# Down projection: the fourth right-hand Winograd sum moved from the vector engine to an accumulating DMA, with new signs, counts and weight-slot release rules

A Trainium2 kernel in raw Bass, reviewed for correctness before it was run.

## The reference

~~~python
import jax, jax.numpy as jnp
from jax import lax
import numpy as np
D_MODEL = 2048
BATCH = 1
SEQ = 256
DEPTH = 1
CHUNK = 64
Q_BLOCK = 128
MEM_LEN = 256
EPS = 1e-6
CONV_WIDTH = 1024
SHORT_CONV_K = 3
DIFF_HEADS = 8
DIFF_QK_DIM = 64
DIFF_V_DIM = 2 * DIFF_QK_DIM
DIFF_QK_WIDTH = DIFF_HEADS * 2 * DIFF_QK_DIM
DIFF_WIDTH = DIFF_HEADS * DIFF_V_DIM
CROSS_HEADS = 4
CROSS_HEAD_DIM = 256
CROSS_WIDTH = CROSS_HEADS * CROSS_HEAD_DIM
N_BRANCH = 3
D_FF = 5632
FFN_CONV_K = 3
IN_SPLITS = (CONV_WIDTH, CONV_WIDTH, CONV_WIDTH, DIFF_QK_WIDTH, DIFF_QK_WIDTH, DIFF_WIDTH, CROSS_WIDTH)
IN_WIDTH = sum(IN_SPLITS)
IN_OFFSETS = tuple(int(o) for o in np.cumsum(IN_SPLITS)[:-1])
kernel_name = "hybrid_gated_conv_diffattn_memxattn_block"
def rmsnorm(x, g):
    xf = x.astype(jnp.float32)
    y = xf * lax.rsqrt(jnp.mean(xf * xf, axis=-1, keepdims=True) + EPS)
    return (y * g.astype(jnp.float32)).astype(x.dtype)
def causal_dwconv(u, w):
    k = w.shape[0]
    return lax.conv_general_dilated(
        u, w[:, None, :].astype(u.dtype), window_strides=(1,), padding=[(k - 1, 0)],
        dimension_numbers=("NWC", "WIO", "NWC"), feature_group_count=u.shape[-1])
def short_conv_mixer(b, c, v, conv_w):
    return b * causal_dwconv(c * v, conv_w)
def diff_attention(q, k, v, lq1, lk1, lq2, lk2, g_sub, lambda_init):
    bsz, seq = q.shape[0], q.shape[1]
    n_blocks = seq // Q_BLOCK
    lam = (jnp.exp(jnp.sum(lq1.astype(jnp.float32) * lk1.astype(jnp.float32)))
           - jnp.exp(jnp.sum(lq2.astype(jnp.float32) * lk2.astype(jnp.float32)))
           + lambda_init)
    qh = q.transpose(0, 2, 3, 1, 4)
    kh = k.transpose(0, 2, 3, 1, 4)
    vh = v.transpose(0, 2, 1, 3)
    q_blocks = jnp.moveaxis(
        qh.reshape(bsz, DIFF_HEADS, 2, n_blocks, Q_BLOCK, DIFF_QK_DIM), 3, 0)
    key_chunk = jnp.arange(seq, dtype=jnp.int32) // CHUNK
    scale = DIFF_QK_DIM ** -0.5
    def block(args):
        qb, start = args
        s = jnp.einsum("bhcqd,bhckd->bhcqk", qb, kh,
                       preferred_element_type=jnp.float32) * scale
        q_chunk = (start + jnp.arange(Q_BLOCK, dtype=jnp.int32)) // CHUNK
        mask = key_chunk[None, :] <= q_chunk[:, None]
        p = jax.nn.softmax(jnp.where(mask, s, -jnp.inf), axis=-1)
        a = p[:, :, 0] - lam * p[:, :, 1]
        return jnp.einsum("bhqk,bhkd->bhqd", a.astype(vh.dtype), vh)
    starts = jnp.arange(n_blocks, dtype=jnp.int32) * Q_BLOCK
    o = lax.map(block, (q_blocks, starts))
    o = o.transpose(1, 0, 3, 2, 4).reshape(bsz, seq, DIFF_HEADS, DIFF_V_DIM)
    o = rmsnorm(o, g_sub) * (1.0 - lambda_init)
    return o.reshape(bsz, seq, DIFF_WIDTH)
def memory_cross_attention(q, mem_n, w_kv):
    bsz, seq = q.shape[0], q.shape[1]
    kv = mem_n @ w_kv
    k, v = jnp.split(kv, 2, axis=-1)
    k = k.reshape(bsz, -1, CROSS_HEADS, CROSS_HEAD_DIM)
    v = v.reshape(bsz, -1, CROSS_HEADS, CROSS_HEAD_DIM)
    s = jnp.einsum("bqhd,bkhd->bhqk", q, k, preferred_element_type=jnp.float32) * CROSS_HEAD_DIM ** -0.5
    p = jax.nn.softmax(s, axis=-1)
    o = jnp.einsum("bhqk,bkhd->bqhd", p.astype(v.dtype), v)
    return o.reshape(bsz, seq, CROSS_WIDTH)
def setup_inputs(seed: int = 0) -> dict:
    key = jax.random.key(seed)
    ks = jax.random.split(key, 26)
    def nrm(k, shape, scale):
        return jax.random.normal(k, shape, jnp.float32) * scale
    def gain(k, shape):
        return 1.0 + 0.05 * jax.random.normal(k, shape, jnp.float32)
    L, D = DEPTH, D_MODEL
    return {
        "x": nrm(ks[0], (BATCH, SEQ, D), 1.0),
        "mem": nrm(ks[1], (BATCH, MEM_LEN, D), 1.0),
        "g_mix_pre": gain(ks[2], (L, D)),
        "w_in": nrm(ks[3], (L, D, IN_WIDTH), D ** -0.5),
        "w_gate": nrm(ks[4], (L, D, N_BRANCH * D), D ** -0.5),
        "b_gate": nrm(ks[5], (L, N_BRANCH * D), 0.02),
        "conv_w": nrm(ks[6], (L, SHORT_CONV_K, CONV_WIDTH), SHORT_CONV_K ** -0.5),
        "w_conv_out": nrm(ks[7], (L, CONV_WIDTH, D), CONV_WIDTH ** -0.5),
        "lambda_q1": nrm(ks[8], (L, DIFF_QK_DIM), 0.1),
        "lambda_k1": nrm(ks[9], (L, DIFF_QK_DIM), 0.1),
        "lambda_q2": nrm(ks[10], (L, DIFF_QK_DIM), 0.1),
        "lambda_k2": nrm(ks[11], (L, DIFF_QK_DIM), 0.1),
        "g_diff_sub": gain(ks[12], (L, DIFF_V_DIM)),
        "w_diff_out": nrm(ks[13], (L, DIFF_WIDTH, D), DIFF_WIDTH ** -0.5),
        "g_mem": gain(ks[14], (L, D)),
        "w_mem_kv": nrm(ks[15], (L, D, 2 * CROSS_WIDTH), D ** -0.5),
        "w_cross_out": nrm(ks[16], (L, CROSS_WIDTH, D), CROSS_WIDTH ** -0.5),
        "w_o": nrm(ks[17], (L, D, D), D ** -0.5),
        "g_mix_post": gain(ks[18], (L, D)),
        "g_ffn_pre": gain(ks[19], (L, D)),
        "w_up": nrm(ks[20], (L, D, 2 * D_FF), D ** -0.5),
        "ffn_conv_w": nrm(ks[21], (L, FFN_CONV_K, 2 * D_FF), FFN_CONV_K ** -0.5),
        "w_down": nrm(ks[22], (L, D_FF, D), D_FF ** -0.5),
        "g_ffn_post": gain(ks[23], (L, D)),
    }
def reference(x, mem, g_mix_pre, w_in, w_gate, b_gate, conv_w, w_conv_out,
              lambda_q1, lambda_k1, lambda_q2, lambda_k2, g_diff_sub, w_diff_out,
              g_mem, w_mem_kv, w_cross_out, w_o, g_mix_post,
              g_ffn_pre, w_up, ffn_conv_w, w_down, g_ffn_post):
    bsz, seq = x.shape[0], x.shape[1]
    for l in range(DEPTH):
        lambda_init = 0.8 - 0.6 * float(np.exp(-0.3 * l))
        h = rmsnorm(x, g_mix_pre[l])
        proj = h @ w_in[l]
        cb, cc, cv, dq, dk, dv, xq = jnp.split(proj, IN_OFFSETS, axis=-1)
        y_conv = short_conv_mixer(cb, cc, cv, conv_w[l]) @ w_conv_out[l]
        y_diff = diff_attention(
            dq.reshape(bsz, seq, DIFF_HEADS, 2, DIFF_QK_DIM),
            dk.reshape(bsz, seq, DIFF_HEADS, 2, DIFF_QK_DIM),
            dv.reshape(bsz, seq, DIFF_HEADS, DIFF_V_DIM),
            lambda_q1[l], lambda_k1[l], lambda_q2[l], lambda_k2[l],
            g_diff_sub[l], lambda_init) @ w_diff_out[l]
        y_cross = memory_cross_attention(
            xq.reshape(bsz, seq, CROSS_HEADS, CROSS_HEAD_DIM),
            rmsnorm(mem, g_mem[l]), w_mem_kv[l]) @ w_cross_out[l]
        gates = jax.nn.sigmoid(h @ w_gate[l] + b_gate[l])
        g_a, g_b, g_c = jnp.split(gates, N_BRANCH, axis=-1)
        merged = g_a * y_conv + g_b * y_diff + g_c * y_cross
        x = x + rmsnorm(merged @ w_o[l], g_mix_post[l])
        h = rmsnorm(x, g_ffn_pre[l])
        u = causal_dwconv(h @ w_up[l], ffn_conv_w[l])
        gate, val = jnp.split(u, 2, axis=-1)
        x = x + rmsnorm((jax.nn.silu(gate) * val) @ w_down[l], g_ffn_post[l])
    return x
_drawn_inputs = setup_inputs
def setup_inputs(seed=0):
    import zlib
    import numpy as np
    out = dict(_drawn_inputs(seed))
    spreads = {}
    factors = {'b_gate': 8.0, 'lambda_k1': 8.0, 'lambda_q2': 8.0, 'g_mem': 8.0}
    for name, (base, spread) in spreads.items():
        noise = np.random.default_rng([zlib.crc32(name.encode()), seed]).standard_normal(out[name].shape)
        drawn = base * np.exp(spread * noise) if base else spread * noise
        out[name] = __import__('jax').numpy.asarray(drawn.astype(out[name].dtype))
    for name, factor in factors.items():
        out[name] = (out[name] * factor).astype(out[name].dtype)
    return out
~~~

## The kernel before

This version passed the check below.

Parts that the change does not touch are left out, as marked.

~~~python
from contextlib import ExitStack
import concourse.bass as bass
from concourse import mybir
F32 = mybir.dt.float32
F32R = mybir.dt.float32r
ALU = mybir.AluOpType
ACT = mybir.ActivationFunctionType
AX = mybir.AxisListType
P = 128
NT = 2
TOK = NT * P
CW = 512
BPC = CW // P
KB = 2
RING = 4
EPS = 1e-6
LAMBDA_INIT = 0.8 - 0.6 * 1.0
AHEAD = 1
MID = [(0, 0), (0, 1), (0, 2), (0, 3), (1, 0), (1, 1), (1, 2), (1, 3)]
SQ = 32
WARM = 6
PLAIN = 1
QUADS = (3, 4)
def build_block_kernel(nc, x, mem, g_mix_pre, w_in, w_gate, b_gate, conv_w, w_conv_out,
# ... lines 25 to 27 left out
    D = x.shape[2]
    CONV = conv_w.shape[2]
    FF = w_down.shape[1]
    CROSS = w_cross_out.shape[1]
    DIFF = w_diff_out.shape[1]
    DH, DQK = 8, 64
    CH, CHD = 4, CROSS // 4
    DK = D // P
    HK = CONV // P
    FK = FF // P
    NCH = D // CW
    NUP = FF // CW
    GATE_OF = (0, 2, 1)
# ... lines 41 to 45 left out
    NP = len(proj)
    turned = [p for p in proj if p[0] in ("mk", "xq", "cv", "cb", "dq", "dk")]
    TI = {p: k for k, p in enumerate(turned)}
    X_COPY = [8, 13, 18, 23]
    X_LOAD = [8, 11, 14, 17]
    CROSS_STEP = 7
    T_MERGE = len(turned)
    CONVS = [p for p in turned if p[0] in ("cv", "cb")]
    R_MERGE = len(CONVS)
    MOVED = 16 * (P // SQ) ** 2
    CB = DK // KB
    OB = HK // KB
    DB = FK // KB
    DBV = -(-DB // RING) * RING
    SB = CB + OB
    N_BR = NP * CB
    N_O = N_BR + 3 * NCH * SB
    N_UP = N_O + NCH * CB
    N_DN = N_UP + 2 * NUP * CB
    E_BR = NP // 2
    E_O = E_BR + 3 * NCH
    E_UP = E_O + NCH // 2
    E_DN = E_UP + NUP
    with ExitStack() as ctx:
        def sem(name):
            return ctx.enter_context(nc.semaphore(name))
        K = 1024
        base = -(-nc.sbuf_base // 32) * 32
        CONST, CONST_SIZE = 48 * K, 3 * K + 512
        RA = CONST + CONST_SIZE
        RB = RA + 32 * K
        RD = RB + 32 * K
        RC = RD + 76 * K
        ctx.enter_context(nc.sbuf_tensor("arena", [P, (RC + 16 * K) // 4], F32))
# ... lines 80 to 94 left out
        NV = 2 * DK + 3 * HK + 1
# ... lines 96 to 202 left out
        S_AT = ((RA + 24 * K, RA + 28 * K), (RA + 4 * K, RA + 12 * K), (RB + 88 * K, RB + 92 * K), (RB + 96 * K, RB + 100 * K))
# ... lines 204 to 209 left out
        PS = ctx.enter_context(nc.psum_tensor("PS", [P, 8, CW], F32))
        ACC = [PS[:, 0:2, :], PS[:, 2:4, :]]
        MID_T = [PS[:, 4 + p % 4, :].rearrange("p (b t) -> p b t", t=P) for p in range(len(MID))]
        TURN = PS[:, 4:6, :].rearrange("p b (c t) -> p (b c) t", t=TOK)
        SCORE = PS[:, 6:8, :]
        SCORE_T = PS[:, 6:8, :].rearrange("p b (c t) -> p (b c) t", t=TOK)
# ... lines 216 to 243 left out
        x_scores, x_top, x_exp, x_norm, x_inv = (sem(n) for n in ("x_scores", "x_top", "x_exp", "x_norm", "x_inv"))
        x_pT, x_pT_in, x_oT, x_hi, x_lo, x_max = (sem(n) for n in ("x_pT", "x_pT_in", "x_oT", "x_hi", "x_lo", "x_max"))
        d_qk, d_scores, d_mask, d_max, d_top, d_exp = (sem(n) for n in ("d_qk", "d_scores", "d_mask", "d_max", "d_top", "d_exp"))
        d_inv, d_scaled, d_a, d_a_in, d_aT, d_o = (sem(n) for n in ("d_inv", "d_scaled", "d_a", "d_a_in", "d_aT", "d_o"))
        d_o_in = sem("d_o_in")
        d_sq, d_ms, d_r, d_on, d_oT, d_hi, d_lo = (sem(n) for n in ("d_sq", "d_ms", "d_r", "d_on", "d_oT", "d_hi", "d_lo"))
        gate_ready, gated_sum, mix_hi = (sem(n) for n in ("gate_ready", "gated_sum", "mix_hi"))
        first_tile, mix_last = sem("first_tile"), sem("mix_last")
        mid_turned, mid_hi, mid_lo = (sem(n) for n in ("mid_turned", "mid_hi", "mid_lo"))
        up_out, up_turned, up_conv = (sem(n) for n in ("up_out", "up_squares", "up_conv"))
        up_in = [sem("up_in_gate"), sem("up_in_value")]
        mix_sq, mix_sum, x_new, h2_sq = (sem(n) for n in ("mix_sq", "mix_sum", "x_new", "h2_sq"))
        silu_done, prod_done, act_hi_done, act_lo_done = (sem(n) for n in ("silu_done", "prod_done", "act_hi_done", "act_lo_done"))
        down_first = sem("down_first")
        s_sums, s_hi_done, s_ready = sem("s_sums"), sem("s_hi_done"), sem("s_ready")
        b_sums, q_copied, folds, added = (sem(n) for n in ("b_sums", "q_copied", "folds", "added"))
        down_sq, down_y, down_sum, out_ready, out_stored = (sem(n) for n in ("down_sq", "down_y", "down_sum", "out_ready", "out_stored"))
        block = ctx.enter_context(nc.Block())
        def cols(w, k0, c0):
            return w[0, k0 * P:(k0 + KB) * P, bass.ds(c0, CW)].rearrange("(c p) n -> p c n", p=P)
        mix_order = ([(0, i) for i in range(CB - KB)] + [(1, i) for i in range(CB - KB)]
                     + [(c, i) for c in range(2) for i in range(CB - KB, CB)])
        def mix_block(c, i):
            return mix_order[CB * c + i] if c < 2 else (c, i)
        def gate_slot(j):
            return gate_conv[:, bass.ds(BPC * j, BPC), :]
        def value_slot(j):
            return value_conv[:, bass.ds(BPC * j, BPC), :]
        def gate_block(j, b):
            return gate_conv[:, bass.ds(BPC * j + b, 1), :].rearrange("p a t -> p (a t)")
        def value_block(j, b):
            return value_conv[:, bass.ds(BPC * j + b, 1), :].rearrange("p a t -> p (a t)")
        PRE = ([(0, i) for i in range(6, 18)], [(2, i) for i in range(8, 12)])
        INNER = (([(1, i) for i in range(6, 10)], [(0, 20), (0, 21), (1, 10), (1, 11)], [(1, i) for i in range(14, 18)]),
                 ([(3, i) for i in range(8, 12)], [(2, i) for i in range(12, 16)], [(3, i) for i in range(12, 16)],
                  [(2, 16), (2, 17), (3, 16), (3, 17)]))
        BETWEEN = (([(0, 18), (0, 19)], [(1, 12), (1, 13)], []), ([], [], [], []))
        POST = ([(1, i) for i in range(18, 22)], [(2, i) for i in range(18, 22)] + [(3, i) for i in range(18, 22)])
        FIRST = {(0, 6), (1, 6), (2, 8), (3, 8)}
        G_UNITS = 11
        unit, at_group = {}, {}
        loads, freed = [], {}
        u = dve_at = 0
        for p in range(2):
            for b in PRE[p]:
                unit[b] = u
                loads.append(b)
                freed[b] = (dve_at, 0, u + 1)
                u, dve_at = u + 1, dve_at + 1
            for f in range(QUADS[p]):
                g = QUADS[0] * p + f
                at_group[p, f] = u
                b11, b12, b21, b22 = (2 * p, 2 * f), (2 * p + 1, 2 * f), (2 * p, 2 * f + 1), (2 * p + 1, 2 * f + 1)
                s1, s4, s7, s9 = INNER[p][f]
                loads += [b11, b12, s1, b22, s4, s7, b21, s9]
                for b, place, du in ((s1, 2, 1), (s4, 7, 4), (b22, 9, 6), (s7, 10, 7), (b21, 12, 8), (s9, 13, 9)):
                    freed[b] = (dve_at + place, 0, u + du + 1)
                freed[b11], freed[b12] = (dve_at + 1, 1, 4 * g + 1), (dve_at + 3, 1, 4 * g + 2)
                for b, du in ((s1, 1), (s4, 4), (s7, 7), (s9, 9)):
                    unit[b] = u + du
                u, dve_at = u + G_UNITS, dve_at + 15
                for b in BETWEEN[p][f]:
                    unit[b] = u
                    loads.append(b)
                    freed[b] = (dve_at, 0, u + 1)
                    u, dve_at = u + 1, dve_at + 1
            for b in POST[p]:
                unit[b] = u
                loads.append(b)
                freed[b] = (dve_at, 0, u + 1)
                u, dve_at = u + 1, dve_at + 1
        UNITS = u
        raw_slot, landed_at, before = {}, {}, {}
        held, filled = [None] * RING, [0] * RING
        for k, b in enumerate(loads):
            r = k if k < RING else min(range(RING), key=lambda r: freed[held[r]][0])
            before[b] = (0, k - RING + 1) if k < RING else freed[held[r]][1:]
            held[r] = b
            filled[r] += 1
            raw_slot[b], landed_at[b] = r, 4 * N_DN + 16 * filled[r]
        assert sorted(loads) == [(c, i) for c in range(NCH) for i in range(DB)]
        def last_group(p):
# ... lines 326 to 332 left out
        def _(sp):
            def load(n, i, w, k0, c0):
                if isinstance(n, int) and RING <= n + i < RING + PLAIN:
                    sp.wait_ge(block_done, n + i - RING + 1)
                elif not isinstance(n, int) or n + i >= RING:
                    sp.wait_ge(lo_ready, n + i - RING + 1)
                    if not isinstance(n, int):
                        sp.sem_inc(stream_pace, 1)
                sp.dma_start(raw[i % RING][:], cols(w, k0, c0)).then_inc(raw_in[i % RING], 16)
            def mem_columns(c0, c1, landed):
                sp.dma_start(mem_sb[:, :, c0:c1], mem[0, :, c0:c1].rearrange("(t p) n -> p t n", p=P)).then_inc(landed, 16)
            def constants():
                for dst, src in ((vec_rows[0:DK, :], g_mix_pre[0].rearrange("(b p) -> b p", p=P)),
# ... lines 346 to 474 left out
                            sp.sem_inc(stream_pace, 1)
                for m in range(P // SQ):
                    sp.dma_start(up_moved[half][SQ * m:SQ * (m + 1), a, :, :].rearrange("p q n -> p (q n)"),
                                 up_stage[half][SQ * a:SQ * (a + 1), m, :, :, :].rearrange("p b t n -> p (b t n)")).then_inc(up_in[half], 16)
            def up_step(j, jp):
                for half in range(2):
                    for i in range(CB):
                        load(N_UP + 2 * CB * j, half * CB + i, w_up, i * KB, half * FF + j * CW)
                        if jp is not None and i < P // SQ:
                            move_squares(jp, half, i)
            up_step(0, None)
            up_step(1, 0)
            with sp.Fori(2, NUP) as j:
                up_step(j, j - 1)
            for k, (c, i) in enumerate(loads):
                by_sum, count = before[c, i]
                if by_sum:
                    sp.wait_ge(b_sums, count)
                else:
                    sp.wait_ge(lo_ready, N_DN + count)
                r = raw_slot[c, i]
                sp.dma_start(raw[r][:], cols(w_down, i * KB, c * CW)).then_inc(raw_in[r], 16)
                if k < P // SQ:
                    move_squares(NUP - 1, 0, k)
                elif 6 <= k < 6 + P // SQ:
                    move_squares(NUP - 1, 1, k - 6)
                if k == 5:
                    sp.wait_ge(block_done, N_DN)
                    sp.dma_start(g_last[:], g_ffn_post[0, :].partition_broadcast(P)).then_inc(glast_in, 16)
            for t in range(NT):
                for g in range(NCH):
                    sp.wait_ge(out_ready, NCH * t + g + 1)
                    sp.dma_start(out[0, t * P:(t + 1) * P, g * CW:(g + 1) * CW],
                                 y_down[:, t, g * CW:(g + 1) * CW]).then_inc(out_stored, 16)
            sp.wait_ge(out_stored, 16 * NT * NCH)
        @block.gpsimd
        def _(pool):
            nc.gpsimd.memset(ident[:], 0.0).then_inc(zero_ready, 1)
            nc.gpsimd.memset(minus_half[:], -0.5).then_inc(zero_ready, 1)
            pool.wait_ge(zero_ready, 2)
            nc.gpsimd.affine_select(out=ident[:], in_=ident[:], compare_op=ALU.not_equal, fill=1.0, base=0,
                                    pattern=[[-1, P]], channel_multiplier=1).then_inc(ident_ready, 1)
            rms_count = [0]
            def rms(dst, sums, width, n=NT):
                nc.gpsimd.tensor_scalar(mean_sq[:, 0:n], sums, 1.0 / width, EPS, ALU.mult, ALU.add).then_inc(rms_mean, 1)
                rms_count[0] += 1
                pool.wait_ge(rms_mean, rms_count[0])
                nc.gpsimd.tensor_tensor(dst, mean_sq[:, 0:n], minus_half[:, 0:n], ALU.pow).then_inc(rms_ready, 1)
                pool.wait_ge(rms_ready, rms_count[0])
            pool.wait_ge(squares, 2)
            rms(r_mem[:], sq_mem[:], D)
            def move_x(g):
                pool.wait_ge(x_copied, g + 1)
                if g >= 2:
                    pool.wait_ge(prep_turned, NCH + g - 1)
                for a in range(P // SQ):
                    for m in range(P // SQ):
                        pool.dma_start(x_moved[g % 2][SQ * m:SQ * (m + 1), a, :, :].rearrange("p q n -> p (q n)"),
                                       x_stage[g % 2][SQ * a:SQ * (a + 1), m, :, :, :].rearrange("p b t n -> p (b t n)")).then_inc(x_moved_in[g % 2], 16)
            for g in range(NCH):
                move_x(g)
            pool.wait_ge(squares, 4)
            rms(r_x[:], sq_x[:], D)
            def head_rows(h):
                if not (isinstance(h, int) and h == 0):
                    pool.wait_ge(d_scores, h)
                nc.gpsimd.tensor_copy(qk_head[:, 0, :], qT[:, bass.ds(h, 1), :])
                nc.gpsimd.tensor_copy(qk_head[:, 1, :], kT[:, bass.ds(h, 1), :]).then_inc(d_qk, 1)
            def head_norm(h):
                pool.wait_ge(d_sq, h + 1)
                pool.sem_inc(norm_pace, 1)
                nc.gpsimd.tensor_scalar(ms_o[:], sq_o[:], 1.0 / P, EPS, ALU.mult, ALU.add).then_inc(d_ms, 1)
                pool.wait_ge(d_ms, h + 1)
                nc.gpsimd.tensor_tensor(r_o[:], ms_o[:], minus_half[:], ALU.pow).then_inc(d_r, 1)
                pool.wait_ge(d_r, h + 1)
            pool.wait_ge(turned_done, T_MERGE)
            pool.wait_ge(x_lo, CH)
            head_rows(0)
            with pool.Fori(1, DH) as h:
                head_rows(h)
                head_norm(h - 1)
            head_norm(DH - 1)
            for t in range(NT):
                pool.wait_ge(mix_sum, t + 1)
                rms(r_mix[:, t:t + 1], sq_mix[:, t:t + 1], D, 1)
            pool.wait_ge(h2_sq, 1)
            rms(r_h2[:], sq_h2[:], D)
            for t in range(NT):
                pool.wait_ge(down_sum, t + 1)
                rms(r_out[:, t:t + 1], sq_down[:, t:t + 1], D, 1)
        @block.scalar
        def _(act):
            act.dma_start(gmem_rows[0:DK, :], g_mem[0].rearrange("(b p) -> b p", p=P)).then_inc(gmem_in, 16)
            act.sem_inc(down_sq, AHEAD)
            act.sem_inc(hi_ready, PLAIN)
            act.wait_ge(zero_ready, 2)
            nc.scalar.activation(table_warm[:], minus_half[:], ACT.Exp)
            def split(n, i, landed=None, inc=1):
                act.wait_ge(raw_in[i % RING], 4 * n + 16 * (i // RING + 1) if landed is None else landed)
                if not isinstance(n, int) or n + i >= RING:
                    act.wait_ge(block_done, n + i - RING + 1)
                nc.scalar.activation(w_hi[i % RING][:], raw[i % RING][:], ACT.Copy).then_inc(hi_ready, inc)
            def prepare_plain(pair):
                act.wait_ge(first_turned, 1)
# ... lines 579 to 768 left out
            def split_kept(n, i, fresh=False):
                act.wait_ge(raw_in[i % RING], 4 * n + 16 * (i // RING + 1))
                if not (fresh and i < RING):
                    act.wait_ge(block_done, n + i - 2 * RING + 1)
                nc.scalar.activation(kept_hi[i][:], raw[i % RING][:], ACT.Copy).then_inc(hi_ready, 1)
            for c in range(NCH):
                for i in range(CB):
# ... lines 776 to 875 left out
            def down_squares(c):
                act.wait_ge(added, (1, 2, 4)[c])
                for t in range(NT):
                    act.wait_ge(down_sq, AHEAD + NT * c + t)
                    nc.scalar.activation(y_chunk(c, t), C_bank(c, t), ACT.Square,
                                         accum_out=sq_part2[:, t, c:c + 1]).then_inc(down_sq, 1)
            def down_hi(n, src):
                act.wait_ge(block_done, n - RING + 1)
                nc.scalar.activation(w_hi[n % RING][:], src[:], ACT.Copy).then_inc(hi_ready, 1)
            def down_split(b, n=None):
                r = raw_slot[b]
                act.wait_ge(raw_in[r], landed_at[b])
                down_hi(N_DN + unit[b] if n is None else n, raw[r])
            def left_hi(f):
                act.wait_ge(s_sums, 5 * (f + 1))
                nc.scalar.activation(S_hi[f][:], S_sum[f][:], ACT.Copy).then_inc(s_hi_done, 1)
            def summed_hi(n, k, src):
                act.wait_ge(b_sums, k)
                down_hi(n, src)
            def seven(p, f):
                n, k = N_DN + at_group[p, f], 4 * (QUADS[0] * p + f)
                s1, s4, s7, s9 = INNER[p][f]
                down_split((2 * p, 2 * f), n)
                if p == 1 and f == 0:
                    down_squares(1)
                down_split(s1)
                if p == 0 and f == 0:
                    value_done(NUP - 1, 7)
                summed_hi(n + 2, k + 1, B_sum)
                summed_hi(n + 3, k + 2, w_sum[(n + 3) % RING])
                down_split(s4)
                summed_hi(n + 5, k + 3, B_sum)
                down_split((2 * p + 1, 2 * f + 1), n + 6)
                down_split(s7)
                down_split((2 * p, 2 * f + 1), n + 8)
                down_split(s9)
                if f == QUADS[p] - 1:
                    act.wait_ge(block_done, n + 1)
                    nc.scalar.activation(y_chunk(2 * p, 0), Q1, ACT.Copy).then_inc(q_copied, 1)
                summed_hi(n + 10, k + 4, B_sum)
            for i, b in enumerate(PRE[0]):
                down_split(b)
                gate_done(NUP - 1, i)
                value_done(NUP - 1, i - 6 if i - 6 < 7 else -1)
                if i == 6:
                    left_hi(0)
            for f in range(QUADS[0]):
                seven(0, f)
                for i, b in enumerate(BETWEEN[0][f]):
                    down_split(b)
                    if i == 0:
                        left_hi(f + 1)
            for b in POST[0]:
                down_split(b)
            for i, b in enumerate(PRE[1]):
# ... lines 931 to 940 left out
            for t in range(NT):
                if t == 0:
                    act.wait_ge(down_first, 1)
                else:
                    act.wait_ge(block_done, N_DN + UNITS)
                act.wait_ge(down_sq, AHEAD + NT * (NCH - 1) + t)
                nc.scalar.activation(y_chunk(NCH - 1, t), C_bank(NCH - 1, t), ACT.Square,
                                     accum_out=sq_part2[:, t, NCH - 1:NCH]).then_inc(down_sq, 1)
        @block.vector
        def _(dve):
            def split(n, i, inc=1):
                dve.wait_ge(hi_ready, n + i + 1)
                nc.vector.tensor_tensor(w_lo[i % RING][:], raw[i % RING][:], w_hi[i % RING][:].bitcast(F32),
                                        ALU.subtract).then_inc(lo_ready, inc)
            def prepare(G, g, src, gains, hi, lo, blocks=range(BPC)):
                for b in blocks:
# ... lines 957 to 969 left out
            def constants():
# ... lines 971 to 977 left out
                dve.wait_ge(lam_mul, 1)
                nc.vector.tensor_reduce(lam_dots[:], lam_prod[:], AX.X, ALU.add).then_inc(lam_dot, 1)
            def turned_conv(k, dst, taps):
                dve.wait_ge(tap0, conv_count(k) + 1)
# ... lines 982 to 1017 left out
            def after_projection(c, i):
# ... lines 1019 to 1028 left out
                if i == 4 and name == "cb":
                    dve.wait_ge(yconv_hi, half + 1)
                    nc.vector.tensor_tensor(y_conv_lo[:, s, :], y_tmp[:], y_conv_hi[:, s, :].bitcast(F32),
                                            ALU.subtract).then_inc(yconv_lo, 1)
            for c, (name, half) in enumerate(proj):
                for i in range(CB):
# ... lines 1035 to 1045 left out
                    if c == 0 and i == 6:
                        dve.wait_ge(plain_hi, 1)
                        nc.vector.tensor_tensor(memT_lo[:, 0:PLAIN * KB, :], mem_plain[:], memT_hi[:, 0:PLAIN * KB, :].bitcast(F32),
                                                ALU.subtract).then_inc(plain_lo, 1)
                    if c == 1 and i == 0:
                        constants()
# ... lines 1052 to 1062 left out
                    if c == 2 and i == 0:
                        dve.wait_ge(lam_e, 1)
                        nc.vector.scalar_tensor_tensor(out=minus_lam[:], in0=lam_exp[:, 1:2], scalar=LAMBDA_INIT, in1=lam_exp[:, 0:1],
                                                       op0=ALU.subtract, op1=ALU.subtract).then_inc(lam_ready, 1)
                    h = c - CROSS_STEP
                    if 0 <= h < CH:
# ... lines 1069 to 1098 left out
                    if 0 <= h < CH and i == 1:
                        dve.wait_ge(x_hi, h + 1)
                        nc.vector.tensor_tensor(y_cross_lo[:, 2 * h:2 * h + 2, :], PS[:, 7, :].rearrange("p (a b) -> p a b", a=2),
                                                y_cross_hi[:, 2 * h:2 * h + 2, :].bitcast(F32), ALU.subtract).then_inc(x_lo, 1)
            def gate_product(r, jp, q_prev):
                dve.wait_ge(block_done, N_BR + SB * (q_prev + 1))
# ... lines 1105 to 1111 left out
                if not first:
# ... lines 1113 to 1123 left out
                    else:
                        nc.vector.tensor_tensor(m, m, gated[:], ALU.add).then_inc(gated_sum, 1)
                    dve.wait_ge(gated_sum, q_prev - NCH + 1)
            def merge_turn(j):
# ... lines 1128 to 1131 left out
            def merge_lo(j, src):
                dve.wait_ge(mix_hi, j + 1)
                nc.vector.scalar_tensor_tensor(out=mixT_lo[:, bass.ds(BPC * j, BPC), :].rearrange("p a t -> p (a t)"),
                                               in0=src.rearrange("p a t -> p (a t)"), scalar=0.5,
                                               in1=mixT_hi[:, bass.ds(BPC * j, BPC), :].bitcast(F32).rearrange("p a t -> p (a t)"),
                                               op0=ALU.mult, op1=ALU.subtract).then_inc(turned_read, 1)
            def branch_step(r, j, rp, jp):
                q = NCH * r + j
                n = N_BR + SB * q
                for i in range(SB):
# ... lines 1142 to 1157 left out
                    if isinstance(j, int):
# ... lines 1159 to 1163 left out
                        if (r, j, i) in ((1, 1, 11), (2, 0, 8)):
                            dve.wait_ge(d_hi, r)
                            s = slice(NCH * (r - 1), NCH * r)
                            nc.vector.scalar_tensor_tensor(out=y_diff_lo[:, s, :].rearrange("p a t -> p (a t)"), in0=o_turned.rearrange("p a t -> p (a t)"),
                                                           scalar=g_sub[:, 0:1], in1=y_diff_hi[:, s, :].bitcast(F32).rearrange("p a t -> p (a t)"),
                                                           op0=ALU.mult, op1=ALU.subtract).then_inc(d_lo, 1)
                    if r < 2:
                        if i == 3:
# ... lines 1172 to 1218 left out
            def split_kept(n, i):
                dve.wait_ge(hi_ready, n + i + 1)
                nc.vector.tensor_tensor(kept_lo[i][:], raw[i % RING][:], kept_hi[i][:].bitcast(F32), ALU.subtract).then_inc(lo_ready, 1)
            def mix_out(c):
                if c == 0:
# ... lines 1224 to 1268 left out
            def value_done(j, i):
# ... lines 1270 to 1281 left out
                if i == 7:
                    dve.wait_ge(act_hi_done, j + 1)
                    nc.vector.tensor_tensor(act_lo[:, bass.ds(BPC * j, BPC), :], value_slot(j),
                                            act_hi[:, bass.ds(BPC * j, BPC), :].bitcast(F32), ALU.subtract).then_inc(act_lo_done, 1)
            def last_out(t):
                s = slice((NCH - 1) * CW, NCH * CW)
                dve.wait_ge(mix_sq, NT * (NCH - 1) + 1 + t)
                nc.vector.tensor_reduce(sq_mix[:, t:t + 1], sq_part[:, t, :], AX.X, ALU.add).then_inc(mix_sum, 1)
                nc.vector.tensor_tensor(y_mix[:, t, s], ACC[1][:, t, :], g_post[:, s], ALU.mult).then_inc(mix_last, 1)
            def new_x(t, g):
# ... lines 1292 to 1296 left out
                nc.vector.scalar_tensor_tensor(out=x_res[:, t, s], in0=y_mix[:, t, s], scalar=r_mix[:, t:t + 1],
                                               in1=x_res[:, t, s], op0=ALU.mult, op1=ALU.add).then_inc(x_new, 1)
            def middle_lo(p):
                t, g = MID[p]
# ... lines 1301 to 1351 left out
                up_step(j, j - 1)
            def down_out(c):
                dve.wait_ge(down_sq, AHEAD + NT * (c + 1))
                for t in range(NT):
                    last = nc.vector.tensor_tensor(y_chunk(c, t), C_bank(c, t), g_last[:, c * CW:(c + 1) * CW], ALU.mult)
                last.then_inc(down_y, 1)
            def left_sums(f):
                a11, a12, a21, a22 = (whole[f][:, KB * k:KB * k + KB, t * P:(t + 1) * P] for t in range(NT) for k in range(2))
                k = slice(2 * KB * f, 2 * KB * (f + 1))
                dve.wait_ge(block_done, N_DN)
                nc.vector.tensor_tensor(whole[f][:], act_hi[:, k, :].bitcast(F32), act_lo[:, k, :].bitcast(F32), ALU.add).then_inc(s_sums, 1)
                dve.wait_ge(s_sums, 5 * f + 1)
                nc.vector.tensor_tensor(S_sum[f][:, 0, :, :], a21, a22, ALU.add).then_inc(s_sums, 1)
                nc.vector.tensor_tensor(S_sum[f][:, 2, :, :], a11, a21, ALU.subtract).then_inc(s_sums, 1)
                dve.wait_ge(s_sums, 5 * f + 2)
                nc.vector.tensor_tensor(S_sum[f][:, 1, :, :], S_sum[f][:, 0, :, :], a11, ALU.subtract).then_inc(s_sums, 1)
                dve.wait_ge(s_sums, 5 * f + 4)
                nc.vector.tensor_tensor(S_sum[f][:, 3, :, :], a12, S_sum[f][:, 1, :, :], ALU.subtract).then_inc(s_sums, 1)
            def left_lo(f):
                dve.wait_ge(s_hi_done, f + 1)
                nc.vector.tensor_tensor(S_lo[f][:], S_sum[f][:], S_hi[f][:].bitcast(F32), ALU.subtract).then_inc(s_ready, 1)
            def down_lo(n, src):
                dve.wait_ge(hi_ready, n + 1)
                nc.vector.tensor_tensor(w_lo[n % RING][:], src[:], w_hi[n % RING][:].bitcast(F32), ALU.subtract).then_inc(lo_ready, 1)
            def down_split(b):
                down_lo(N_DN + unit[b], raw[raw_slot[b]])
            def difference(dst, a, b):
                nc.vector.tensor_tensor(dst[:], a[:], b[:], ALU.subtract).then_inc(b_sums, 1)
            def landed(b):
                dve.wait_ge(raw_in[raw_slot[b]], landed_at[b])
            def fold(p):
                q1, w, v, x = y_chunk(2 * p, 0), y_chunk(2 * p, 1), y_chunk(2 * p + 1, 0), y_chunk(2 * p + 1, 1)
                dve.wait_ge(q_copied, p + 1)
                dve.wait_ge(block_done, last_group(p) + 6)
                if p:
                    dve.wait_ge(block_done, last_group(p) + G_UNITS)
                nc.vector.tensor_tensor(v, Q6, q1, ALU.add).then_inc(folds, 1)
                dve.wait_ge(folds, 4 * p + 1)
                nc.vector.tensor_tensor(w, Q7, v, ALU.add).then_inc(folds, 1)
                nc.vector.tensor_tensor(v, Q5, v, ALU.add).then_inc(folds, 1)
                dve.wait_ge(folds, 4 * p + 2)
                nc.vector.tensor_tensor(x, Q5, w, ALU.add).then_inc(folds, 1)
            def add(c, done):
                dve.wait_ge(folds, 4 * (c // 2) + 4)
                dve.wait_ge(block_done, done)
                for t in range(NT):
                    last = nc.vector.tensor_tensor(C_bank(c, t), C_bank(c, t), y_chunk(c, t), ALU.add)
                last.then_inc(added, 1)
            def seven(p, f):
                n = N_DN + at_group[p, f]
                s1, s4, s7, s9 = INNER[p][f]
                b11, b12, b21, b22 = (raw[raw_slot[b]] for b in ((2 * p, 2 * f), (2 * p + 1, 2 * f), (2 * p, 2 * f + 1), (2 * p + 1, 2 * f + 1)))
                T3 = w_sum[(n + 3) % RING]
                down_lo(n, b11)
                landed((2 * p + 1, 2 * f))
                if p == 0 and f == 0:
                    dve.wait_ge(up_conv, 2 * NUP)
                else:
                    q, e = (p, f - 1) if f else (p - 1, QUADS[0] - 1)
                    dve.wait_ge(lo_ready, N_DN + at_group[q, e] + G_UNITS)
                difference(B_sum, b12, b11)
                if p == 1 and f == 0:
                    down_out(1)
                down_split(s1)
                landed((2 * p + 1, 2 * f + 1))
                dve.wait_ge(block_done, n + 3 - RING + 1)
                difference(T3, b22, b12)
                down_lo(n + 2, B_sum)
                dve.wait_ge(lo_ready, n + 3)
                difference(B_sum, b22, B_sum)
                down_lo(n + 3, T3)
                down_split(s4)
                if p == 0 and f == 0:
                    value_done(NUP - 1, 7)
                down_lo(n + 5, B_sum)
                down_lo(n + 6, b22)
                down_split(s7)
                landed((2 * p, 2 * f + 1))
                dve.wait_ge(lo_ready, n + 6)
                difference(B_sum, b21, B_sum)
                down_lo(n + 8, b21)
                down_split(s9)
                down_lo(n + 10, B_sum)
            for i, b in enumerate(PRE[0]):
                down_split(b)
                gate_done(NUP - 1, i)
                value_done(NUP - 1, i - 6 if i - 6 < 6 else -1)
                if i == 6:
                    left_sums(0)
                if i == 7:
                    left_lo(0)
            value_done(NUP - 1, 6)
            for f in range(QUADS[0]):
                seven(0, f)
                for i, b in enumerate(BETWEEN[0][f]):
# ... lines 1447 to 1476 left out
            for t in range(NT):
                c = slice((NCH - 1) * CW, NCH * CW)
                dve.wait_ge(down_sq, AHEAD + NT * (NCH - 1) + t + 1)
                nc.vector.tensor_reduce(sq_down[:, t:t + 1], sq_part2[:, t, :], AX.X, ALU.add).then_inc(down_sum, 1)
                nc.vector.tensor_tensor(y_down[:, t, c], C_bank(NCH - 1, t), g_last[:, c], ALU.mult).then_inc(down_y, 1)
                dve.wait_ge(rms_ready, 6 + t)
                for g in range(NCH):
# ... lines 1484 to 1486 left out
                    nc.vector.scalar_tensor_tensor(out=y_down[:, t, s], in0=y_down[:, t, s], scalar=r_out[:, t:t + 1],
                                                   in1=x_res[:, t, s], op0=ALU.mult, op1=ALU.add).then_inc(out_ready, 1)
        @block.tensor
        def _(pe):
            def multiply(n, i, nblk, hi, lo, acc, inc=1, kb=None):
                pe.wait_ge(lo_ready, n + i + 1)
                for c in range(KB):
                    k = KB * (i if kb is None else kb) + c
# ... lines 1495 to 1503 left out
            def multiply_plain(i, acc):
                pe.wait_ge(raw_in[i], 16)
                pe.wait_ge(plain_ready, i + 1)
                for c in range(KB):
# ... lines 1508 to 1513 left out
                last.then_inc(block_done, 1)
            def warm(count):
                for _ in range(count):
                    nc.tensor.matmul(PS[:, 3, 0:P], ident[:], ident[:], start=True, stop=True)
# ... lines 1518 to 1612 left out
            def multiply_out(n, i, hi, lo):
                pe.wait_ge(lo_ready, n + i + 1)
                for c in range(KB):
                    k = KB * (i - CB) + c
# ... lines 1617 to 1639 left out
            def by_tile(n, a_hi, a_lo, acc, ready, after):
                for t in range(NT):
                    s = slice(t * P, (t + 1) * P)
                    for i in range(CB):
                        if t == 0:
                            pe.wait_ge(lo_ready, n + i + 1)
                        ready(t, i)
                        for c in range(KB):
# ... lines 1648 to 1697 left out
            def product(n, bank, hi, lo, start=False):
                pe.wait_ge(lo_ready, n + 1)
                for c in range(KB):
                    b_hi, b_lo = w_hi[n % RING][:, c, :], w_lo[n % RING][:, c, :]
# ... lines 1702 to 1704 left out
                last.then_inc(block_done, 1)
            def down_multiply(b, tiles=range(NT), wait=True, count=True):
                (cc, i), n = b, N_DN + unit[b]
                if wait:
                    pe.wait_ge(lo_ready, n + 1)
                for c in range(KB):
                    k, first = KB * i + c, b in FIRST
# ... lines 1712 to 1720 left out
            def seven(p, f):
# ... lines 1722 to 1733 left out
                if p == 0:
                    pe.wait_ge(act_lo_done, AHEAD + s1[1] // 2 + 1)
                down_multiply(s1)
                product(n + 2, Q5, S_hi[f][:, 0, :, :], S_lo[f][:, 0, :, :], f == 0)
# ... lines 1738 to 1762 left out
            for b in POST[1][:RING]:
                down_multiply(b)
            pe.wait_ge(added, 3)
            for t in range(NT):
                for b in POST[1][RING:]:
# ... lines 1768 to 1770 left out
_INS = ['x', 'mem', 'g_mix_pre', 'w_in', 'w_gate', 'b_gate', 'conv_w', 'w_conv_out', 'lambda_q1', 'lambda_k1',
        'lambda_q2', 'lambda_k2', 'g_diff_sub', 'w_diff_out', 'g_mem', 'w_mem_kv', 'w_cross_out', 'w_o',
        'g_mix_post', 'g_ffn_pre', 'w_up', 'ffn_conv_w', 'w_down', 'g_ffn_post']
def kernel(**inputs):
# ... lines 1775 to 1780 left out
    for name in _INS:
        a = _np.ascontiguousarray(inputs[name])
        arrays[f"in_{name}_dram"] = a
        args.append(nc.dram_tensor(f"in_{name}_dram", a.shape, _mybir.dt.from_np(a.dtype), kind="ExternalInput").ap())
    out = nc.dram_tensor("out_0_dram", inputs["x"].shape, _mybir.dt.float32, kind="ExternalOutput").ap()
# ... lines 1786 to 1789 left out
~~~

## The change

The seven-product scheme of the down projection builds four sums of weight blocks per group on the vector engine. This change takes the fourth off that engine: the third sum is stored negated, so a DMA from the gpsimd queue can add `b21` into `B_sum` with `accum_op=ALU.add`. The second left-hand sum is negated to match, so every product keeps its value. A new semaphore `b_fourth` tells ScalarE that the sum is ready and tells the weight loader that `b21` has been used. The group's vector work drops from 15 instructions to 14.

~~~diff
--- before.py
+++ after.py
@@ -255,9 +255,9 @@
         mix_sq, mix_sum, x_new, h2_sq = (sem(n) for n in ("mix_sq", "mix_sum", "x_new", "h2_sq"))
         silu_done, prod_done, act_hi_done, act_lo_done = (sem(n) for n in ("silu_done", "prod_done", "act_hi_done", "act_lo_done"))
         down_first = sem("down_first")
         s_sums, s_hi_done, s_ready = sem("s_sums"), sem("s_hi_done"), sem("s_ready")
-        b_sums, q_copied, folds, added = (sem(n) for n in ("b_sums", "q_copied", "folds", "added"))
+        b_sums, b_fourth, q_copied, folds, added = (sem(n) for n in ("b_sums", "b_fourth", "q_copied", "folds", "added"))
         down_sq, down_y, down_sum, out_ready, out_stored = (sem(n) for n in ("down_sq", "down_y", "down_sum", "out_ready", "out_stored"))
         block = ctx.enter_context(nc.Block())
         def cols(w, k0, c0):
             return w[0, k0 * P:(k0 + KB) * P, bass.ds(c0, CW)].rearrange("(c p) n -> p c n", p=P)
@@ -295,14 +295,15 @@
                 at_group[p, f] = u
                 b11, b12, b21, b22 = (2 * p, 2 * f), (2 * p + 1, 2 * f), (2 * p, 2 * f + 1), (2 * p + 1, 2 * f + 1)
                 s1, s4, s7, s9 = INNER[p][f]
                 loads += [b11, b12, s1, b22, s4, s7, b21, s9]
-                for b, place, du in ((s1, 2, 1), (s4, 7, 4), (b22, 9, 6), (s7, 10, 7), (b21, 12, 8), (s9, 13, 9)):
+                for b, place, du in ((s1, 2, 1), (s4, 7, 4), (b22, 9, 6), (s7, 10, 7), (s9, 12, 9)):
                     freed[b] = (dve_at + place, 0, u + du + 1)
-                freed[b11], freed[b12] = (dve_at + 1, 1, 4 * g + 1), (dve_at + 3, 1, 4 * g + 2)
+                freed[b11], freed[b12] = (dve_at + 1, 1, 3 * g + 1), (dve_at + 3, 1, 3 * g + 2)
+                freed[b21] = (dve_at + 12, 2, 16 * (g + 1))
                 for b, du in ((s1, 1), (s4, 4), (s7, 7), (s9, 9)):
                     unit[b] = u + du
-                u, dve_at = u + G_UNITS, dve_at + 15
+                u, dve_at = u + G_UNITS, dve_at + 14
                 for b in BETWEEN[p][f]:
                     unit[b] = u
                     loads.append(b)
                     freed[b] = (dve_at, 0, u + 1)
@@ -486,11 +487,13 @@
             up_step(1, 0)
             with sp.Fori(2, NUP) as j:
                 up_step(j, j - 1)
             for k, (c, i) in enumerate(loads):
-                by_sum, count = before[c, i]
-                if by_sum:
+                reader, count = before[c, i]
+                if reader == 1:
                     sp.wait_ge(b_sums, count)
+                elif reader == 2:
+                    sp.wait_ge(b_fourth, count)
                 else:
                     sp.wait_ge(lo_ready, N_DN + count)
                 r = raw_slot[c, i]
                 sp.dma_start(raw[r][:], cols(w_down, i * KB, c * CW)).then_inc(raw_in[r], 16)
@@ -558,8 +561,14 @@
                 pool.wait_ge(mix_sum, t + 1)
                 rms(r_mix[:, t:t + 1], sq_mix[:, t:t + 1], D, 1)
             pool.wait_ge(h2_sq, 1)
             rms(r_h2[:], sq_h2[:], D)
+            for p in range(2):
+                for f in range(QUADS[p]):
+                    b21 = (2 * p, 2 * f + 1)
+                    pool.wait_ge(raw_in[raw_slot[b21]], landed_at[b21])
+                    pool.wait_ge(lo_ready, N_DN + at_group[p, f] + 6)
+                    pool.dma_start(B_sum[:], raw[raw_slot[b21]][:], accum_op=ALU.add).then_inc(b_fourth, 16)
             for t in range(NT):
                 pool.wait_ge(down_sum, t + 1)
                 rms(r_out[:, t:t + 1], sq_down[:, t:t + 1], D, 1)
         @block.scalar
@@ -892,9 +901,9 @@
             def summed_hi(n, k, src):
                 act.wait_ge(b_sums, k)
                 down_hi(n, src)
             def seven(p, f):
-                n, k = N_DN + at_group[p, f], 4 * (QUADS[0] * p + f)
+                n, k = N_DN + at_group[p, f], 3 * (QUADS[0] * p + f)
                 s1, s4, s7, s9 = INNER[p][f]
                 down_split((2 * p, 2 * f), n)
                 if p == 1 and f == 0:
                     down_squares(1)
@@ -911,9 +920,10 @@
                 down_split(s9)
                 if f == QUADS[p] - 1:
                     act.wait_ge(block_done, n + 1)
                     nc.scalar.activation(y_chunk(2 * p, 0), Q1, ACT.Copy).then_inc(q_copied, 1)
-                summed_hi(n + 10, k + 4, B_sum)
+                act.wait_ge(b_fourth, 16 * (QUADS[0] * p + f + 1))
+                down_hi(n + 10, B_sum)
             for i, b in enumerate(PRE[0]):
                 down_split(b)
                 gate_done(NUP - 1, i)
                 value_done(NUP - 1, i - 6 if i - 6 < 7 else -1)
@@ -1363,11 +1373,11 @@
                 dve.wait_ge(s_sums, 5 * f + 1)
                 nc.vector.tensor_tensor(S_sum[f][:, 0, :, :], a21, a22, ALU.add).then_inc(s_sums, 1)
                 nc.vector.tensor_tensor(S_sum[f][:, 2, :, :], a11, a21, ALU.subtract).then_inc(s_sums, 1)
                 dve.wait_ge(s_sums, 5 * f + 2)
-                nc.vector.tensor_tensor(S_sum[f][:, 1, :, :], S_sum[f][:, 0, :, :], a11, ALU.subtract).then_inc(s_sums, 1)
+                nc.vector.tensor_tensor(S_sum[f][:, 1, :, :], a11, S_sum[f][:, 0, :, :], ALU.subtract).then_inc(s_sums, 1)
                 dve.wait_ge(s_sums, 5 * f + 4)
-                nc.vector.tensor_tensor(S_sum[f][:, 3, :, :], a12, S_sum[f][:, 1, :, :], ALU.subtract).then_inc(s_sums, 1)
+                nc.vector.tensor_tensor(S_sum[f][:, 3, :, :], a12, S_sum[f][:, 1, :, :], ALU.add).then_inc(s_sums, 1)
             def left_lo(f):
                 dve.wait_ge(s_hi_done, f + 1)
                 nc.vector.tensor_tensor(S_lo[f][:], S_sum[f][:], S_hi[f][:].bitcast(F32), ALU.subtract).then_inc(s_ready, 1)
             def down_lo(n, src):
@@ -1417,19 +1427,16 @@
                 dve.wait_ge(block_done, n + 3 - RING + 1)
                 difference(T3, b22, b12)
                 down_lo(n + 2, B_sum)
                 dve.wait_ge(lo_ready, n + 3)
-                difference(B_sum, b22, B_sum)
+                difference(B_sum, B_sum, b22)
                 down_lo(n + 3, T3)
                 down_split(s4)
                 if p == 0 and f == 0:
                     value_done(NUP - 1, 7)
                 down_lo(n + 5, B_sum)
                 down_lo(n + 6, b22)
                 down_split(s7)
-                landed((2 * p, 2 * f + 1))
-                dve.wait_ge(lo_ready, n + 6)
-                difference(B_sum, b21, B_sum)
                 down_lo(n + 8, b21)
                 down_split(s9)
                 down_lo(n + 10, B_sum)
             for i, b in enumerate(PRE[0]):
~~~

## The check

The check is the build for the chip, then a run in the instruction-level simulator with its race detector on. The run must end, and the outputs must be finite and agree with the reference within bounds. The ways it can end:

A. it passes
B. a data race: two accesses to the same memory (SBUF, PSUM or DRAM) that nothing orders, a PSUM bank conflict among them
C. a semaphore race: a wait that different increments can meet, or an increment or clear that is not ordered with a wait and can change what the wait sees
D. deadlock or hang: instructions wait on each other for ever, whether the build finds the cycle, the simulator stops, or the run times out
E. NaN or inf turns up in an output or on the way
F. wrong values: finite, but they differ from the reference by more than the check allows
G. a read of memory that was never written or still holds another tile's data, or an access out of bounds
H. the build refuses the kernel: no space, an operand or instruction that the hardware rules do not allow, or a check of the builder such as low-precision accumulation
I. the chip stops the program with an error

## The review, before the run

**Algebra: safe.** The third sum is now `B_sum - b22`, which is minus the old b22 − T1. Adding b21 gives b21 − (b22 − T1), the old fourth sum. `S_sum[f][:, 1]` becomes a11 − S1, so unit n+5 multiplies two negated factors. `S_sum[f][:, 3]` becomes a12 plus that, which is unchanged.

**Counts: safe.** `b_sums` now rises by 3 per group. ScalarE uses `k = 3 * (...)` with k+1, k+2 and k+3. The releases of b11 and b12 use 3g+1 and 3g+2. `b_fourth` rises by 16 per group and ScalarE waits for `16 * (QUADS[0] * p + f + 1)`.

**`B_sum`: safe.**
- The DMA waits for `lo_ready` at n+6, so both ScalarE and VectorE have finished with the third sum.
- ScalarE's unit n+10 waits for `b_fourth`, and VectorE follows through `hi_ready`.
- The next group's first difference waits for the previous group's last `lo_ready`.

**Dropped `landed(b21)` on VectorE: safe.** `down_lo(n + 8, b21)` waits for `hi_ready`, and ScalarE waited for `raw_in` before that.

**Accumulating DMA: plausible.** The Trainium skill's DMA page ties accumulate to the gpsimd path, which is the path used. No dtype cast is visible.

**Progress: safe.** Each Pool wait concerns work that VectorE and SP reach without the Pool DMA behind that wait or a later one. The `down_sum` waits come later.

**Release of b21's raw slot: least trusted.** This block has three readers: the Pool DMA, ScalarE's hi copy at n+8 and VectorE's lo subtraction at n+8. The old release was `lo_ready` at u+9, after the last of them. The new one is `freed[b21] = (dve_at + 12, 2, 16 * (g + 1))`, so SP waits only for `b_fourth`. That DMA may start once unit n+5 is split, and nothing orders it after unit n+8.

An earlier SP wait could still cover the gap. s9 and b21 now tie at place 12, and `min` takes the lower slot index. If s9's slot goes first, SP has waited for u+10, which covers n+8.

- Pass 0, each of three groups: s9 is in slot 0 and b21 in slot 1. The s9 slot is reloaded first, so these are safe by luck of the tie.
- Pass 1, g = 3: `at_group` is 57 and `dve_at` is 66. The slots on entry are freed at 64, 65, 63 and 62.
  - b11 takes slot 3, b12 slot 2, s1 slot 0 and b22 slot 1.
  - s4 then takes slot 3, s7 slot 0, b21 slot 2 and s9 slot 3.
  - The slots end as s7 at 76, b22 at 75, b21 at 78 and s9 at 78.

The next group's loads follow:
- (2,2) takes slot 1 and waits for `lo_ready` at N_DN+64.
- (3,2) takes slot 0 and waits for N_DN+65.
- (2,12) meets the tie in slots 2 and 3 and takes slot 2, which holds b21 = (2,1). It waits only for `b_fourth` ≥ 64.

Block (2,1) is unit 65, whose split is finished only at `lo_ready` N_DN+66. SP has proved 65. So the load of (2,12) into `raw[2]` is unordered against ScalarE's copy and VectorE's subtraction of `raw[2]`. ScalarE's unit n+8 also waits for PE's `block_done`, so it can lag. `BETWEEN[1]` is empty, so nothing intervenes.

The pattern repeats after g = 4 (b21 slot 0, s9 slot 1), g = 5 (slots 2 and 3) and g = 6, where (2,20) takes slot 0.

The DMA's latency probably lets the reads finish in simulated time, so the values may be right. A detector that works from ordering still reports the pair. The `raw_in[2]` increments of that load are likewise unordered with ScalarE's wait, a lesser chance of a semaphore report first.

Chances: A 8%, B 77%, C 6%, D 1%, E 0.5%, F 2%, G 0.5%, H 4%, I 1%.

Forecast: B

## The result

The version failed with a data race.

~~~text
RaceCondition: Single-core race (core 0)
WRITE(raw2_51) without proper synchronization with prior op READ(raw2_51) which is DVE instruction #1382, but this WRITE is only synchronized with DVE instructions through #1381. The current op is SDMA packets on HWDGE queue of SP (qSPDynamicHW) engines 0,1,2,3,4,5,6,7,8,9,10,11,12,13,14,15 (#1324 on engine 0).
Prior Instruction I-6102 : DVE TensorTensor wait:S[hi_ready]>=562 out=[dt.float32r@w_lo1_58_set:[[1024, 128], [1, 1024]]] in=[dt.float32@raw2_51_set:[[1024, 128], [1, 1024]], dt.float32@w_hi1_54_set:[[1024, 128], [1, 1024]]] op=AluOpType.subtract  update:S[lo_ready]++1
Current Instruction I-1881 :  SP DMACopy wait:S[b_fourth]>=64 out=[dt.float32@raw2_51_set:[[1024, 128], [512, 2], [1, 512]]] in=[dt.float32@in_w_down_dram_set+6292480:[[2048, 128], [262144, 2], [1, 512]]] queue=qSPDynamicHW mode=Copy oob_is_err=True cce_op=AluOpType.bypass single_packet=False ant_dge_precooked=True  update:S[raw_in2]+=16
~~~

## The repair

A later version passed the same check. Against the failing version:

~~~diff
--- before.py
+++ after.py
@@ -276,36 +276,37 @@
         PRE = ([(0, i) for i in range(6, 18)], [(2, i) for i in range(8, 12)])
         INNER = (([(1, i) for i in range(6, 10)], [(0, 20), (0, 21), (1, 10), (1, 11)], [(1, i) for i in range(14, 18)]),
                  ([(3, i) for i in range(8, 12)], [(2, i) for i in range(12, 16)], [(3, i) for i in range(12, 16)],
                   [(2, 16), (2, 17), (3, 16), (3, 17)]))
         BETWEEN = (([(0, 18), (0, 19)], [(1, 12), (1, 13)], []), ([], [], [], []))
         POST = ([(1, i) for i in range(18, 22)], [(2, i) for i in range(18, 22)] + [(3, i) for i in range(18, 22)])
         FIRST = {(0, 6), (1, 6), (2, 8), (3, 8)}
         G_UNITS = 11
         unit, at_group = {}, {}
-        loads, freed = [], {}
+        loads, freed, fourth = [], {}, {}
         u = dve_at = 0
         for p in range(2):
             for b in PRE[p]:
                 unit[b] = u
                 loads.append(b)
                 freed[b] = (dve_at, 0, u + 1)
                 u, dve_at = u + 1, dve_at + 1
             for f in range(QUADS[p]):
                 g = QUADS[0] * p + f
                 at_group[p, f] = u
                 b11, b12, b21, b22 = (2 * p, 2 * f), (2 * p + 1, 2 * f), (2 * p, 2 * f + 1), (2 * p + 1, 2 * f + 1)
                 s1, s4, s7, s9 = INNER[p][f]
                 loads += [b11, b12, s1, b22, s4, s7, b21, s9]
                 for b, place, du in ((s1, 2, 1), (s4, 7, 4), (b22, 9, 6), (s7, 10, 7), (s9, 12, 9)):
                     freed[b] = (dve_at + place, 0, u + du + 1)
                 freed[b11], freed[b12] = (dve_at + 1, 1, 3 * g + 1), (dve_at + 3, 1, 3 * g + 2)
-                freed[b21] = (dve_at + 12, 2, 16 * (g + 1))
+                freed[b21] = (dve_at + 12, 2, u + 9)
+                fourth[u + 9] = 16 * (g + 1)
                 for b, du in ((s1, 1), (s4, 4), (s7, 7), (s9, 9)):
                     unit[b] = u + du
                 u, dve_at = u + G_UNITS, dve_at + 14
                 for b in BETWEEN[p][f]:
                     unit[b] = u
                     loads.append(b)
                     freed[b] = (dve_at, 0, u + 1)
                     u, dve_at = u + 1, dve_at + 1
             for b in POST[p]:
@@ -486,19 +487,20 @@
             up_step(0, None)
             up_step(1, 0)
             with sp.Fori(2, NUP) as j:
                 up_step(j, j - 1)
             for k, (c, i) in enumerate(loads):
                 reader, count = before[c, i]
                 if reader == 1:
                     sp.wait_ge(b_sums, count)
                 elif reader == 2:
-                    sp.wait_ge(b_fourth, count)
+                    sp.wait_ge(b_fourth, fourth[count])
+                    sp.wait_ge(lo_ready, N_DN + count)
                 else:
                     sp.wait_ge(lo_ready, N_DN + count)
                 r = raw_slot[c, i]
                 sp.dma_start(raw[r][:], cols(w_down, i * KB, c * CW)).then_inc(raw_in[r], 16)
                 if k < P // SQ:
                     move_squares(NUP - 1, 0, k)
                 elif 6 <= k < 6 + P // SQ:
                     move_squares(NUP - 1, 1, k - 6)
                 if k == 5:
~~~

## Which parts matter

Each of these was run through the same check:

- only the part of the repair at lines 285 to 285 (from `loads, freed = [], {}`) of the failing version: failed with a data race, as before
- the repair without its part at lines 495 to 495 (from `sp.wait_ge(b_fourth, count)`) of the failing version: deadlocked ("DeadlockException: Deadlock detected! / simulate(): machine quiescent with 40 timeline(s) still parked — deadlock: /   core 0 I-10820: parked on DeviceAcquire { device: Engine { engine: PE, component: WAIT_STAGE }, role: OTHER, parts: DeviceParts { mask: 65535, mode: 0 } }")

## Why

The fault is the release rule for b21's raw slot: `freed[b21] = (dve_at + 12, 2, 16 * (g + 1))`. With reader 2, SP waits only for `b_fourth` before it reloads that slot.

The slot has three readers. They are the Pool accumulate into `B_sum`, ScalarE's hi copy for unit n+8, and VectorE's `down_lo(n + 8, b21)`. `b_fourth` reports only the first. The accumulate needs `lo_ready` at n+6 and the landed block, so it may finish before unit n+8 is split. The old rule waited for `lo_ready` at u+9, after VectorE's read.

The message fits one place exactly.
- The DMA reads `w_down` at offset 6292480. That is 3072 × 2048 + 1024, so row 3072 and column 1024, which is block (2, 12).
- Its wait, `S[b_fourth]>=64`, is 16 × 4, so g = 3.
- For g = 3, `at_group` is 12 + 13 + 13 + 11 + 4 + 4 = 57.
- The read waits for `S[hi_ready]>=562`, so its unit number is 561. If that is unit 57 + 8 = 65, N_DN is 496, which needs NP = 18. That agrees with the reference's widths (14 + 4 chunks of 512), though `proj` itself is not printed. 561 mod 4 is 1, which matches `w_lo1` and `w_hi1`.

Before this load SP had loaded (2, 2) after `lo_ready` N_DN+64 and (3, 2) after N_DN+65. The latter proves unit 64, the s7 split, which is the VectorE instruction just before `down_lo(n + 8, b21)` in the code. So SP is ordered "only synchronized with DVE instructions through #1381", while the read is #1382.

In the first pass the tie at place 12 sends the s9 slot to be reloaded first. That wait of u+10 covers n+8, so the first report comes at g = 3.

The repair stores u+9 in `freed[b21]`, keeps the DMA count in `fourth[u + 9]`, and makes SP wait for both `sp.wait_ge(b_fourth, fourth[count])` and `sp.wait_ge(lo_ready, N_DN + count)`. The added `lo_ready` wait cures the race. VectorE's subtraction lies behind it, and ScalarE's copy lies behind that subtraction's `hi_ready` wait. The `b_fourth` wait is still needed for Pool's read, because `lo_ready` at u+9 does not wait for the accumulate. Dropping it is not run.

The line `loads, freed, fourth = [], {}, {}` only creates the table; alone it left the race as before.

Without the change at the wait, SP runs `sp.wait_ge(b_fourth, count)` with a unit count. In code order SP loads (1, 2), for group 1, before that group's b21, (0, 3). The load of (1, 2) reuses the slot of (0, 1) and would wait for `b_fourth` ≥ 12 + 9 = 21. Group 0's accumulate gives 16. The next 16 come from Pool's second accumulate, which waits for (0, 3) to land, and SP issues that load later. By this count SP waits for Pool and Pool for SP. The printed deadlock shows PE parked, at an instruction that cannot be placed here. This failure comes from mixing two units of count and says nothing against the `lo_ready` wait.

The sign changes, the three `b_sums` per group and ScalarE's new wait stay in the passing version and are not part of the fault. Whether the simulated values went wrong is not settled.

## On a chip

It could do harm on a chip: if ScalarE or VectorE lagged far enough, the load of (2, 12) would overwrite `raw[2]` before or during the split of (2, 1), and wrong weights would enter a product. No wait in the printed code prevents this, and the Trainium skill's architecture overview says the engines synchronize only through semaphores; no chip run is shown, so how often the DMA's latency would hide it is unknown.

## The review in hindsight

The review was right, down to the block, the slot and the wait value. The deciding step was to list all three readers of b21's slot and then ask what SP had already proved through its earlier waits: "Block (2,1) is unit 65, whose split is finished only at `lo_ready` N_DN+66. SP has proved 65." The message says the same thing as instructions #1381 and #1382.

Running the slot allocation by hand also mattered. It showed that the first pass is covered by the s9 reload and that the first exposed trip is g = 3. A slot walk of the first group alone would have found no exposed load.

The remark that latency "probably lets the reads finish in simulated time" is not settled by the run, and the forecast did not rest on it. No real flaw shows.

## What to carry to other kernels

When one of several readers of a buffer moves to another engine or to a DMA, the buffer's release must still be ordered after every reader that stays behind; where nothing orders the new reader after them, its semaphore is an additional wait, not a replacement. Where a slot allocator chooses the reuse order, run it through all trips, since another slot's wait can cover the gap in some trips and not in others. When a table's count changes its unit, change the wait that uses it together with it: here a unit count against a DMA semaphore deadlocked.
